# A change to a kernel

A Trainium2 kernel in raw Bass. Each change is traced through the code before it is run; then its result is given, and at the end why.

## The inputs

From the reference program:

~~~python
D_MODEL = 1024
BATCH = 1
SEQ = 512
DEPTH = 2
GRID_W = 64
CTX_LEN = 256
HEAD_DIM = 64
A_HEADS = 8
A_KV_HEADS = 2
B_HEADS = 8
WIN_R = 8
WIN_C = 16
C_HEADS = 4
C_DK = 128
C_DV = 128
CONV_K = 5
CHUNK = 64
Q_BLOCK = 128
D_FF = 4 * D_MODEL
N_BRANCH = 3
ROPE_BASE = 10000.0
EPS = 1e-6
A_Q = A_HEADS * HEAD_DIM
A_KV = A_KV_HEADS * HEAD_DIM
B_W = B_HEADS * HEAD_DIM
C_K = C_HEADS * C_DK
C_V = C_HEADS * C_DV
BRANCH_W = A_Q
IN_SPLITS = (A_Q, A_KV, A_KV, B_W, B_W, B_W, 2 * C_K + C_V, C_V, 2 * C_HEADS, 2 * C_HEADS, N_BRANCH * D_MODEL)
IN_OFFSETS = [int(o) for o in np.cumsum(IN_SPLITS)[:-1]]
N_IN = sum(IN_SPLITS)
F32 = jnp.float32
kernel_name = 'hybrid_dit_gqa_natten_gdelta'
_drawn_inputs = setup_inputs
def setup_inputs(seed: int = 0) -> dict:
    key = jax.random.key(seed)
    ks = jax.random.split(key, 24)
    def nrm(k, shape, scale):
        return scale * jax.random.normal(k, shape, F32)
    def gain(k, shape):
        return 1.0 + 0.02 * jax.random.normal(k, shape, F32)
    dt = jnp.exp(jax.random.uniform(ks[10], (DEPTH, 2, C_HEADS), F32, math.log(1e-3), math.log(1e-1)))
    return {
        'x': nrm(ks[0], (BATCH, SEQ, D_MODEL), 1.0),
        'c': nrm(ks[1], (BATCH, D_MODEL), 1.0),
        'ctx': nrm(ks[2], (BATCH, CTX_LEN, D_MODEL), 1.0),
        'c_ctx': nrm(ks[3], (D_MODEL,), 1.0),
        'w_mod': nrm(ks[4], (DEPTH, D_MODEL, 6 * D_MODEL), 0.5 * D_MODEL ** -0.5),
        'b_mod': nrm(ks[5], (DEPTH, 6 * D_MODEL), 0.01),
        'norm_mix': gain(ks[6], (DEPTH, D_MODEL)),
        'w_in': nrm(ks[7], (DEPTH, D_MODEL, N_IN), D_MODEL ** -0.5),
        'q_norm_a': gain(ks[8], (DEPTH, HEAD_DIM)),
        'k_norm_a': gain(ks[9], (DEPTH, HEAD_DIM)),
        'rpb_b': nrm(ks[11], (DEPTH, B_HEADS, 2 * WIN_R - 1, 2 * WIN_C - 1), 0.1),
        'conv_c': nrm(ks[12], (DEPTH, CONV_K, 2 * C_K + C_V), CONV_K ** -0.5),
        'a_log_c': jnp.log(jax.random.uniform(ks[13], (DEPTH, 2, C_HEADS), F32, 1.0, 16.0)),
        'dt_bias_c': dt + jnp.log(-jnp.expm1(-dt)),
        'o_norm_c': gain(ks[14], (DEPTH, C_DV)),
        'w_branch': nrm(ks[15], (DEPTH, N_BRANCH, BRANCH_W, D_MODEL), BRANCH_W ** -0.5),
        'w_out': nrm(ks[16], (DEPTH, D_MODEL, D_MODEL), D_MODEL ** -0.5),
        'norm_ffn': gain(ks[17], (DEPTH, D_MODEL)),
        'w_ffn1': nrm(ks[18], (DEPTH, D_MODEL, D_FF), D_MODEL ** -0.5),
        'w_ffn2': nrm(ks[19], (DEPTH, D_FF, D_MODEL), D_FF ** -0.5),
        'norm_final': gain(ks[20], (D_MODEL,)),
    }
def setup_inputs(seed=0):
    import zlib
    import numpy as np
    out = dict(_drawn_inputs(seed))
    spreads = {}
    factors = {'b_mod': 2.698,
     'norm_mix': 8.0,
     'q_norm_a': 8.0,
     'k_norm_a': 8.0,
     'rpb_b': 23.861,
     'o_norm_c': 8.0,
     'norm_ffn': 4.414,
     'norm_final': 8.768}
    for name, (base, spread) in spreads.items():
        noise = np.random.default_rng([zlib.crc32(name.encode()), seed]).standard_normal(out[name].shape)
        drawn = base * np.exp(spread * noise) if base else spread * noise
        out[name] = jnp.asarray(drawn.astype(out[name].dtype))
    for name, factor in factors.items():
        out[name] = (out[name] * factor).astype(out[name].dtype)
    return out
~~~

## The kernel

This version passes the check below. Parts that the changes do not touch are left out, as marked.

~~~python
from contextlib import ExitStack
import numpy as np
import concourse.bass as bass
from concourse import mybir
F32 = mybir.dt.float32
F32R = mybir.dt.float32r
ALU = mybir.AluOpType
ACT = mybir.ActivationFunctionType
AX = mybir.AxisListType
P = 128
D = 1024
KC = D // P
LAT, CTX = 512, 256
TOK = LAT + CTX
TT, LT = TOK // P, LAT // P
DEPTH = 2
GRID_W, ROWS = 64, LAT // 64
HD = 64
A_H, A_KV, B_H, C_H = 8, 2, 8, 4
WIN_R, WIN_C = 8, 16
CONV = 5
FF = 4 * D
EPS = 1e-6
NEG = -1e30
SCALE = HD ** -0.5
O_QA, O_KA, O_VA, O_QB, O_KB, O_VB, O_QKV, O_Z, O_BETA, O_A, O_GATE = (
    int(v) for v in np.cumsum([0, 512, 128, 128, 512, 512, 512, 1536, 512, 8, 8]))
SLOT = KC * P
NRAW, NSPL = 3, 3
# ... lines 30 to 36 stand in the diff
    i = np.arange(P)
    same = (i[:, None] // 64) == (i[None, :] // 64)
    c[:, C_ID:C_ID + P] = np.eye(P)
# ... lines 40 to 49 left out
    freq = (10000.0 ** (-np.arange(0, HD // 2, 2, dtype=np.float32) / np.float32(HD // 2))).astype(np.float32)
    pair = (i % HD) // 2
    pos = np.where((pair < 16)[:, None], (t // GRID_W)[None, :], (t % GRID_W)[None, :]).astype(np.float32)
# ... lines 53 to 63 stand in the diff
        self.sem = ctx.enter_context(nc.semaphore(name))
        self.n, self.book, self.name = 0, book, name
    def mark(self, *key, by=1):
        self.n += by
        self.book[(self.name,) + key] = self.n
        return self.sem, by
    def at(self, *key):
# ... lines 71 to 77 stand in the diff
            return ctx.enter_context(nc.sbuf_tensor(name, shape, F32))
        def sig(name):
            return Signal(nc, ctx, name, book)
# ... lines 81 to 83 left out
        cst = sb("cst", [P, C_N])
        pcols = sb("pcols", [P, 2, P])
        ccol = sb("ccol", [P, KC, 32])
# ... lines 87 to 93 stand in the diff
        R = sb("R", [P, RN])
        fh, fl = (nc.alloc_sbuf_tensor_at(n, [P, 2, GF, TOK], F32R, offset=r_at + 4 * o)
                  for n, o in (("fh", 0), ("fl", 2 * GF * TOK)))
        PS = [ctx.enter_context(nc.psum_tensor(f"ps{i}", [P, 1024], F32)) for i in range(4)]
        def r(at, *shape):
            n = int(np.prod(shape))
            v = R[:, at:at + n]
            if len(shape) == 2:
                v = v.rearrange("p (a b) -> p a b", a=shape[0])
            if len(shape) == 3:
                v = v.rearrange("p (a b c) -> p a b c", a=shape[0], b=shape[1])
            return v
        ident, ones, blk, rot = (cst[:, c:c + P] for c in (C_ID, C_ONE, C_BLK, C_ROT))
        oC, oA, oB = r(0, 4, TOK), r(3072, 4, TOK), r(6144, 4, TOK)
        S0 = 9216
# ... lines 109 to 115 left out
        U0 = 15360
# ... lines 117 to 132 left out
        abc = sb("abc", [P, 2, 8])
        qk = r(S0, 6, TOK)
        va = r(S0 + 4608, TT, 128)
# ... lines 136 to 151 stand in the diff
        NG = FF // P // GF
# ... lines 153 to 165 left out
        ps_full = [ctx.enter_context(nc.semaphore(f"ps_full{i}")) for i in range(4)]
        ps_free = [ctx.enter_context(nc.semaphore(f"ps_free{i}")) for i in range(4)]
        w_full = [ctx.enter_context(nc.semaphore(f"w_full{i}")) for i in range(NRAW)]
        params_in, cond_in, consts_in = sig("params_in"), sig("cond_in"), sig("consts_in")
# ... lines 170 to 176 stand in the diff
            n = turn["n"]
            turn["n"] += 1
            book[("ps",) + key] = n
            if n >= 4:
                pe.wait_ge(ps_free[n % 4], 2 * (n // 4))
            return PS[n % 4]
        def full(*key):
            n = book.get(("ps",) + key, 0) if book["final"] else 0
            return ps_full[n % 4], n // 4 + 1
        def filled(*key):
            return ps_full[book[("ps",) + key] % 4], 1
        def pair(*key):
            return PS[book.get(("ps",) + key, 0) % 4]
        def free(*key, by=2):
            return ps_free[book.get(("ps",) + key, 0) % 4], by
        def read(*key):
            n = book.get(("ps",) + key, 0) if book["final"] else 0
            return ps_free[n % 4], 2 * (n // 4 + 1)
# ... lines 195 to 202 stand in the diff
        c_order = [4, 5, 6, 7, 8, 9, 10, 11, 0, 1, 2, 3]
        def mod_slot(l, i):
            cb, kk = divmod(i, 4)
            src = a["w_mod"][l, :, 512 * cb:512 * cb + 512].rearrange("(p k) n -> p k n", k=KC)
# ... lines 207 to 245 left out
        where, counts = {}, [0] * NRAW
        order = []
# ... lines 248 to 267 left out
        def _(pe):
            turn["n"] = 0
            mm, tr = nc.tensor.matmul, nc.tensor.transpose
# ... lines 271 to 293 left out
            def modulation_columns(l, cb):
                pe.wait_ge(*read("mod", l, cb))
                ps = take(pe, "modT", l, cb)
                tr(ps[:, 0:P], mrow[:, :], ident).then_inc(*filled("modT", l, cb))
            def b_project(l, x):
                name, m = ("qb", "kb", "vb")[x // 4], x % 4
                key = (name if x < 8 else "vbT", l, m)
                project(key, weights(pe, l, name, m), TOK if l == 0 or x >= 4 else LAT)
# ... lines 302 to 348 stand in the diff
                    pe.wait_ge(*act_done.at("sq", l, which, k))
                    for t0, t1 in ((0, LAT), (LAT, TOK))[:1 if ntok == LAT else 2]:
                        last = mm(ps[:, t0:t1], ones, sq_n[:, k % 2, t0:t1], start=(k == 0), stop=(k == KC - 1))
                    if k < KC - 1:
                        last.then_inc(*pe_done.mark("ss", l, which, k))
                last.then_inc(*filled("ss", l, which))
            pe.wait_ge(*consts_in.at())
            for l in range(DEPTH):
# ... lines 357 to 415 left out
                for s in range(TT):
# ... lines 417 to 468 left out
                    for c in range(2):
# ... lines 470 to 483 left out
                        for d in range(2):
                            t, cc, n = tiles[d][s], (c if d == 0 else 1 - c), 2 * s + c
                            lo, hi = 64 * cc, 64 * cc + 64
                            S = state[:, n % 2, :, :]
# ... lines 488 to 519 left out
                for j in range(6):
# ... lines 521 to 525 left out
                    last.then_inc(*filled("ass", l, j))
                    b_project(l, 2 * j)
                    pe.wait_ge(*dve_done.at("qkn", l, j))
                    ps = take(pe, "rot", l, j)
# ... lines 530 to 537 stand in the diff
                    slot_read(l, "gate", x, "gate", l, x)
# ... lines 539 to 544 left out
                    last.then_inc(*filled("br", l, x))
# ... lines 546 to 568 left out
            tr(ps[:, 0:KC], prow[0:KC, :], ident[0:KC, 0:KC]).then_inc(*filled("params", DEPTH))
            norm(DEPTH, "fin", LAT)
            pe.wait_ge(*act_done.at("fin", KC - 1))
            for t in range(LT):
                ps = take(pe, "fin", t)
                for k in range(KC):
                    last = tr(ps[:, k * P:k * P + P], fin_T[:, k, t * P:t * P + P], ident)
# ... lines 576 to 607 stand in the diff
            for t in range(TT):
                src = a["x"][0, t * P:t * P + P, :] if t < LT else a["ctx"][0, (t - LT) * P:(t - LT) * P + P, :]
                sp.dma_start(r(S0 + 1024 * t, 1024), src).then_inc(*x_in[t].mark(by=16))
            for n, (l, name, i, kn, pieces, _) in enumerate(slots):
                if n >= NRAW:
                    before = slots[n - NRAW][:3]
                    if slots[n - NRAW][5]:
                        sp.wait_ge(*pool_done.at("wlo", *before))
# ... lines 616 to 628 left out
        def _(act):
# ... lines 630 to 668 left out
            for l in range(DEPTH):
# ... lines 670 to 728 left out
                for s in range(TT):
# ... lines 730 to 750 left out
                    for c in range(2):
                        for d in range(2):
                            n, lo = 2 * s + c, 64 * (c if d == 0 else 1 - c)
# ... lines 754 to 770 left out
                A(vraw[:, 0, :], pair("vaT", l)[:, 0:TOK], ACT.Copy).then_inc(*free("vaT", l))
                act.wait_ge(*full("va", l))
                A(flat(va), pair("va", l)[:, 0:TOK], ACT.Copy).then_inc(*free("va", l))
                act.wait_ge(*read("va", l))
                for j in range(6):
                    n = TOK if j >= 4 else nt
                    if j:
# ... lines 778 to 784 stand in the diff
                        n = TOK if x >= 4 else nt
# ... lines 786 to 799 stand in the diff
                    if x >= 2:
                        act.wait_ge(*dve_done.at("merge", l, x - 2))
                    A(gsig[:, x % 2, 0:nt], pair("gate", l, x)[:, 0:nt], ACT.Sigmoid).then_inc(*free("gate", l, x))
                for k in range(KC):
                    act.wait_ge(*dve_done.at("merge", l, 23))
                    A(hh[:, k, 0:nt], mT[:, k, 0:nt], ACT.Copy).then_inc(*act_done.mark("mhi", l, k))
# ... lines 806 to 829 left out
        def _(dve):
            V = nc.vector
            def norm(l, which, ntok):
# ... lines 833 to 838 left out
                for k in range(KC + 1):
# ... lines 840 to 847 left out
                    if k:
                        dve.wait_ge(*act_done.at("hhi", l, which, k - 1))
# ... lines 850 to 885 stand in the diff
                    dve.wait_ge(*full("modT", *((l, cb - 1) if cb else (0, 11))))
# ... lines 887 to 899 left out
            def norm_gain(l, w):
                dve.wait_ge(*read("modT", l, 6 * w + 3))
# ... lines 902 to 908 stand in the diff
# ... lines 909 to 921 left out
                W = TOK + 4
# ... lines 923 to 946 left out
                for p in range(15):
                    if p < 12:
# ... lines 949 to 952 left out
                        for q in range(CONV):
                            tap = pcol[:, R_CONV + 12 * q + j:R_CONV + 12 * q + j + 1]
                            if q == 0:
                                ins = V.tensor_scalar(cacc[:, j % 2, 0:W], craw[:, j % 2, 0:W], tap, None, ALU.mult)
                            else:
                                dve.wait_ge(*dve_done.at("tap", l, j, q - 1))
                                ins = V.scalar_tensor_tensor(out=cacc[:, j % 2, 0:W], in0=craw[:, j % 2, q:q + W],
# ... lines 960 to 985 left out
# ... lines 986 to 992 stand in the diff
# ... lines 993 to 1012 left out
                        V.tensor_tensor(pbuf[d], pbuf[d], p2buf[d], ALU.mult).then_inc(*dve_done.mark("A", l, s, d))
# ... lines 1014 to 1027 left out
                            V.tensor_tensor(flat(xbuf[d]), pair("X", l, s, d, i)[:, 0:512], flat(xbuf[d]), ALU.add)\
# ... lines 1029 to 1055 left out
                to = TT if l == 0 else LT
# ... lines 1057 to 1072 left out
                for j in range(6):
# ... lines 1074 to 1083 left out
                    dve.wait_ge(*pool_done.at("cos", l, j))
                    dve.wait_ge(*read("rot", l, j))
                    V.tensor_tensor(qk[:, j, 0:LAT], rtmp[:, 0, :], rtmp[:, 1, :], ALU.add)\
                        .then_inc(*dve_done.mark("rope", l, j))
                    for m in {4: (0,), 5: (1, 2, 3)}.get(j, ()):
                        dve.wait_ge(*full("vb", l, m))
# ... lines 1090 to 1097 stand in the diff
                    dve.wait_ge(*read("gate", l, x))
                    g, acc = gsig[:, x % 2, 0:nt], mT[:, dc, 0:nt]
                    V.tensor_tensor(g if n else acc, pair("br", l, x)[:, 0:nt], g, ALU.mult).then_inc(*free("br", l, x))
                    dve.wait_ge(*read("br", l, x))
                    if n:
                        V.tensor_tensor(acc, acc, g, ALU.add).then_inc(*dve_done.mark("merge", l, x))
# ... lines 1104 to 1138 left out
        def _(pool):
            G = nc.gpsimd
# ... lines 1141 to 1165 left out
            def split(l, name, i=0):
# ... lines 1167 to 1169 left out
                G.tensor_tensor(slot_view(wl, n % NSPL, l, name, i), w,
                                slot_view(wh, n % NSPL, l, name, i).bitcast(F32), ALU.subtract)\
                    .then_inc(*pool_done.mark("wlo", l, name, i))
            def normed(l, which, ntok):
                pool.wait_ge(*dve_done.at("rs", l, which))
                for k in range(KC):
                    if k >= 3:
                        pool.wait_ge(*(act_done.at("fin", k - 3) if which == "fin" else dve_done.at("h", l, which, k - 3)))
                    G.tensor_tensor(ht[:, k % 3, 0:ntok], xT[:, k, 0:ntok], rs_n[:, 0:ntok], ALU.mult)\
                        .then_inc(*pool_done.mark("hx", l, which, k))
            for l in range(DEPTH):
                load_params(l)
            for l in range(DEPTH):
                nt = TOK if l == 0 else LAT
                if l:
                    pool.wait_ge(*dve_done.at("g", l - 1))
                for u, name in enumerate(("a_log_c", "dt_bias_c")):
                    pool.dma_start(abc[:, u, :], a[name][l].rearrange("(a d) h -> a (d h)", a=1).to_broadcast([P, 8]))\
                        .then_inc(*abc_in.mark(l, by=16))
# ... lines 1189 to 1193 left out
                pool.wait_ge(*pool_done.at("hx", l, "mix", KC - 1))
                pool.dma_start(x_store, R[:, XT0:RN]).then_inc(*spilled.mark(l, by=16))
                split(l, "ba")
# ... lines 1197 to 1215 stand in the diff
# ... lines 1216 to 1255 left out
                to = TT if l == 0 else LT
# ... lines 1257 to 1269 left out
                for j in range(6):
                    pool.wait_ge(*dve_done.at("qkn", l, j))
                    if j:
                        pool.wait_ge(*dve_done.at("rope", l, j - 1))
                    G.tensor_tensor(rtmp[:, 1, :], qk[:, j, 0:LAT], cst[:, C_COS:C_COS + LAT], ALU.mult)\
                        .then_inc(*pool_done.mark("cos", l, j))
                    for x in (2 * j + 2, 2 * j + 3):
                        if x < 12:
# ... lines 1278 to 1302 stand in the diff
                for i in range(8):
# ... lines 1304 to 1315 left out
_INS = ["x", "c", "ctx", "c_ctx", "w_mod", "b_mod", "norm_mix", "w_in", "q_norm_a", "k_norm_a", "rpb_b", "conv_c",
        "a_log_c", "dt_bias_c", "o_norm_c", "w_branch", "w_out", "norm_ffn", "w_ffn1", "w_ffn2", "norm_final"]
# ... lines 1318 to 1327 stand in the diff
    arrays = {k: np.ascontiguousarray(inputs[k]) for k in _INS}
    arrays["consts"] = constants()
    book = {"final": False}
# ... lines 1331 to 1336 left out
~~~

## The check

Each version is built for the chip and then run in the instruction-level simulator with its race detector on. The run must end, and the outputs must be finite and agree with the reference within bounds. A version can fail by a data race, a semaphore race, a deadlock, NaN or inf, wrong values, a read of memory that it has not written, or a refusal by the build. The simulator fills memory that was never written with NaN and refuses most reads of bytes that still belong to an earlier tile.

## Change 1, to the kernel above

~~~diff
--- before.py
+++ after.py
@@ -30,7 +30,7 @@
 GF = 4
 C_ID, C_ONE, C_BLK, C_ROT, C_UI, C_LI, C_US, C_LS, C_COS, C_SIN, C_MASK = (
     int(v) for v in np.cumsum([0, P, P, P, P, P, P, P, P, LAT, LAT]))
-C_N = C_MASK + GRID_W
+C_N = C_MASK + 3 * 32
 R_BMOD, R_MIX, R_FFN, R_CONV, R_ONORM, R_QN, R_KN, R_FIN = 0, 48, 56, 64, 124, 125, 126, 127
 def constants():
     c = np.zeros((P, C_N), np.float32)
@@ -53,11 +53,13 @@
     ang = pos * freq[pair % 16][:, None]
     c[:, C_COS:C_COS + LAT] = np.cos(ang)
     c[:, C_SIN:C_SIN + LAT] = np.sin(ang)
-    col = i % GRID_W
-    c0 = np.clip(col - WIN_C // 2, 0, GRID_W - WIN_C)
-    kc = np.arange(GRID_W)
-    inside = (kc[None, :] >= c0[:, None]) & (kc[None, :] < c0[:, None] + WIN_C)
-    c[:, C_MASK:C_MASK + GRID_W] = np.where(inside, 0.0, NEG)
+    half = i // 64
+    for pat, (q0, k0) in enumerate(((2, 1), (0, 0), (6, 4))):
+        col = 8 * (q0 + half) + i % 8
+        c0 = np.clip(col - WIN_C // 2, 0, GRID_W - WIN_C)
+        kcol = np.repeat(8 * (k0 + np.arange(4)), 8) + np.tile(np.arange(8), 4)
+        inside = (kcol[None, :] >= c0[:, None]) & (kcol[None, :] < c0[:, None] + WIN_C)
+        c[:, C_MASK + 32 * pat:C_MASK + 32 * pat + 32] = np.where(inside, 0.0, NEG)
     return c
 class Signal:
     def __init__(self, nc, ctx, name, book):
@@ -71,7 +73,7 @@
         if self.book["final"]:
             return self.sem, self.book[(self.name,) + key]
         return self.sem, 1
-def program(nc, a, out, scratch, toeplitz, x_store, book):
+def program(nc, a, out, x_store, book):
     book["final"] = book.get("final", False)
     with ExitStack() as ctx:
         def sb(name, shape):
@@ -87,7 +89,7 @@
         modcs = sb("modcs", [P, 2, 48, 2])
         gains = sb("gains", [P, 2, 2, KC, 2])
         small = sb("small", [P, 64])
-        eps = sb("eps", [P, 1])
+        eps = sb("eps", [P, 2])
         XT0, RN = 21504, 27648
         r_at = nc.sbuf_base if not callable(nc.sbuf_base) else nc.sbuf_base()
         r_at = (r_at + 31) // 32 * 32
@@ -136,16 +138,18 @@
         asq, arr = r(6144, TOK), r(6144 + TOK, TOK)
         rtmp = r(6144 + 2 * TOK, 2, LAT)
         qB, kB, vB = r(S0 + 5376, 4, TOK), r(S0 + 8448, 4, TOK), r(S0 + 11520, TT, 512)
-        prob = r(S0 + 14592, 2, TOK)
-        probT = r(S0 + 16128, 3, TT, P)
-        ebias = r(S0, 2, 14, GRID_W)
-        stat = sb("stat", [P, 2, 4])
+        vS = r(S0 + 14592, 3, 512)
+        vraw = r(S0 + 16128, 2, TOK)
+        prob = {"A": [r(6144 + 2 * TOK * b, 2, TOK) for b in range(2)],
+                "B": [r(S0 + 16128 + 1024 * b, 2, 512) for b in range(2)]}
+        probT = {"A": r(S0 + 16128, 2, TT, P), "B": r(S0 + 3584, 2, 4, P)}
+        ebias = r(S0, 4, 3, 256)
+        eraw = r(S0 + 3072, 2, 8, 32)
+        stat = sb("stat", [P, 4, 4])
         mT = r(S0, KC, TOK)
         gsig = r(S0 + 6144, 2, TOK)
-        vraw = prob
         prow = sb("prow", [P, P])
         craw_c = sb("craw_c", [P, 2, KC])
-        bpad = R[0:B_H * 15, U0 + 10240:U0 + 10240 + 127]
         mrow = sb("mrow", [P, P])
         tiles = ([4, 5, 0, 1, 2, 3], [5, 4, 3, 2, 1, 0])
         masks = {k: cst[:, c:c + P] for k, c in (("UI", C_UI), ("LI", C_LI), ("US", C_US), ("LS", C_LS))}
@@ -170,7 +174,7 @@
         spilled, x_back = sig("spilled"), sig("x_back")
         x_in = [sig(f"x_in{t}") for t in range(TT)]
         act_done, dve_done, pool_done, pe_done = sig("act_done"), sig("dve_done"), sig("pool_done"), sig("pe_done")
-        abc_in, rpb_in, pad_out, skew_out, out_done, e_in = (sig(n) for n in ("abc_in", "rpb_in", "pad_out", "skew_out", "out_done", "e_in"))
+        abc_in, out_done, e_in = (sig(n) for n in ("abc_in", "out_done", "e_in"))
         block = ctx.enter_context(nc.Block())
         turn = {"n": 0, "w": 0}
         def take(pe, *key):
@@ -195,8 +199,14 @@
         def read_first(*key):
             sem, n = read(*key)
             return sem, n - 1
-        def att_items(l):
-            return [(h, t) for h in range(A_H) for t in range(TT if l == 0 else LT)]
+        def att_pairs(l):
+            return [(br, hp, t) for br in "AB" for hp in range(A_H // 2) for t in range(TT if l == 0 else LT)]
+        def key_tiles(br, t):
+            return 2 if t >= LT else (TT if br == "A" else 4)
+        def score_ps(l, p):
+            return (PS[0], PS[1]) if att_pairs(l)[p][0] == "A" else (PS[p % 2][:, 0:512], PS[p % 2][:, 512:1024])
+        def by_window(v):
+            return v.rearrange("p (r g c) -> p g r c", r=8, g=8)
         w_in = a["w_in"]
         def cols(w, l, c0, n=P, r0=0, rn=KC):
             return w[l, r0 * P:(r0 + rn) * P, c0:c0 + n].rearrange("(k p) n -> p k n", p=P)
@@ -302,47 +312,82 @@
                 slot_read(l, name, m, *key)
                 if x >= 9:
                     turn_values(("vb", l, m - 1), vraw[:, (m - 1) % 2, :], read("vbT", l, m - 1), vB)
+                    turn_shifted(l, m - 1)
             def turn_values(key, src, i, into):
                 pe.wait_ge(*i)
                 ps = take(pe, *key)
                 for t in range(TT):
                     last = tr(ps[:, t * P:t * P + P], src[:, t * P:t * P + P], ident)
                 last.then_inc(*filled(*key))
-            def attention(l, br):
-                q, k, v = (qk, qk, va) if br == "A" else (qB, kB, vB)
-                work = att_items(l)
-                for i in range(len(work) + 4):
-                    if i < len(work):
-                        h, t = work[i]
-                        if i == 0:
-                            pe.wait_ge(*(dve_done.at("rope", l, 5) if br == "A" else read("kb", l, 3)))
-                            pe.wait_ge(*(read("va", l) if br == "A" else read("vb", l, 3)))
-                        lo = HD * (h % 2)
-                        kc = 4 + h // 4 if br == "A" else h // 2
-                        qs = q[lo:lo + HD, h // 2, t * P:t * P + P]
-                        ps = take(pe, "S", br, l, i)
-                        if t < LT:
-                            mm(ps[:, 0:LAT], qs, k[lo:lo + HD, kc, 0:LAT], start=True, stop=True)
-                            last = mm(ps[:, LAT:TOK], qs, k[lo:lo + HD, kc, LAT:TOK], start=True, stop=True)
+            def turn_shifted(l, m):
+                ps = take(pe, "vbs", l, m)
+                for i in range(3):
+                    last = tr(ps[:, i * P:i * P + P], vraw[:, m % 2, 64 + i * P:64 + i * P + P], ident)
+                last.then_inc(*filled("vbs", l, m))
+            def attention(l):
+                work = att_pairs(l)
+                for i in range(4):
+                    pe.wait_ge(ps_free[i], 2 * ((turn["n"] - i + 3) // 4))
+                for p in range(len(work) + 2):
+                    if p < len(work):
+                        br, hp, t = work[p]
+                        if p == 0:
+                            pe.wait_ge(*dve_done.at("rope", l, 5))
+                            pe.wait_ge(*read("va", l))
+                        if (br, hp, t) == ("B", 0, 0):
+                            pe.wait_ge(*read("kb", l, 3))
+                            pe.wait_ge(*read("vb", l, 3))
+                            pe.wait_ge(*read("vbs", l, 3))
+                        back = 1 if br == "A" or work[p - 1][0] == "A" else 2
+                        if p:
+                            pe.wait_ge(*act_done.at("exp", l, p - back, 1))
+                        ps = score_ps(l, p)
+                        ctx = (LAT, TOK)
+                        if t >= LT:
+                            runs = ((0, ctx),)
+                        elif br == "A":
+                            runs = ((0, (0, LAT)), (LAT, ctx))
                         else:
-                            last = mm(ps[:, 0:CTX], qs, k[lo:lo + HD, kc, LAT:TOK], start=True, stop=True)
-                        last.then_inc(*filled("S", br, l, i))
-                    if i >= 2:
-                        ps = take(pe, "T", br, l, i - 2)
-                        if i >= 4:
-                            h, t = work[i - 4]
-                            b0 = 0 if t < LT else LT
-                            c0 = HD * (h // 4 if br == "A" else h)
-                            pe.wait_ge(*read("T", br, l, i - 4))
-                            for b in range(b0, TT):
-                                last = mm(ps[0:HD, TOK:TOK + P], v[:, b, c0:c0 + HD], probT[:, (i - 4) % 3, b - b0, :],
-                                          start=(b == b0), stop=(b == TT - 1))
-                        if i - 2 < len(work):
-                            nk = TT if work[i - 2][1] < LT else TT - LT
-                            pe.wait_ge(*dve_done.at("prob", br, l, i - 2))
+                            w0 = (0, 64, 192, 256)[t]
+                            runs = ((0, (w0, w0 + 256)), (256, ctx))
+                        for c0, (n0, n1) in runs:
+                            for u in range(2):
+                                lo = HD * u
+                                q, k = (qk[:, hp, :], qk[:, 4 + hp // 2, :]) if br == "A" else (qB[:, hp, :], kB[:, hp, :])
+                                last = mm(ps[u][:, c0:c0 + n1 - n0], q[lo:lo + HD, t * P:t * P + P], k[lo:lo + HD, n0:n1],
+                                          start=True, stop=True)
+                        last.then_inc(*pe_done.mark("S", l, p))
+                    if p >= 2:
+                        br, hp, t = work[p - 2]
+                        nk = key_tiles(br, t)
+                        pe.wait_ge(*act_done.at("probT", l, p - 2))
+                        pe.wait_ge(*dve_done.at("probT", l, p - 2))
+                        if p >= 3:
+                            pe.wait_ge(*act_done.at("o", l, p - 3))
+                        if br == "A":
+                            vt = [va[:, b, :] for b in range(TT - nk, TT)]
+                        else:
+                            vt = [vB[:, 4, :], vB[:, 5, :]]
+                            if t < LT:
+                                vt = [(vB[:, 0, :], vB[:, 1, :]), (vS[:, 0, :], vS[:, 1, :]),
+                                      (vS[:, 1, :], vS[:, 2, :]), (vB[:, 2, :], vB[:, 3, :])][t] + tuple(vt)
+                        for b in range(nk):
+                            for u in range(2):
+                                c0 = HD * (hp // 2 if br == "A" else 2 * hp + u)
+                                last = mm(PS[3][HD * u:HD * u + HD, 512:512 + P], vt[b][:, c0:c0 + HD],
+                                          probT[br][:, u, b, :], start=(b == 0), stop=(b == nk - 1))
+                        last.then_inc(*pe_done.mark("O", l, p - 2))
+                    if 1 <= p <= len(work):
+                        br, hp, t = work[p - 1]
+                        nk = key_tiles(br, t)
+                        for u in range(2):
+                            pe.wait_ge(*pool_done.at("prob", l, p - 1, u))
                             for b in range(nk):
-                                last = tr(ps[:, b * P:b * P + P], prob[:, i % 2, b * P:b * P + P], ident)
-                        last.then_inc(*filled("T", br, l, i - 2))
+                                to = PS[2][:, 512 * u + P * b:512 * u + P * b + P] if b < 4 else \
+                                    PS[3][:, 256 * u + P * (b - 4):256 * u + P * (b - 4) + P]
+                                last = tr(to, prob[br][(p - 1) % 2][:, u, b * P:b * P + P], ident)
+                            last.then_inc(*pe_done.mark("T", l, p - 1, u))
+                pe.wait_ge(*act_done.at("o", l, len(work) - 1))
             def norm(l, which, ntok):
                 ps = take(pe, "ss", l, which)
                 for k in range(KC):
@@ -530,8 +575,8 @@
                     mm(ps[:, 0:LAT], rot, qk[:, j, 0:LAT], start=True, stop=True).then_inc(*filled("rot", l, j))
                     b_project(l, 2 * j + 1)
                 turn_values(("vb", l, 3), vraw[:, 1, :], read("vbT", l, 3), vB)
-                attention(l, "A")
-                attention(l, "B")
+                turn_shifted(l, 3)
+                attention(l)
                 nt = TOK if l == 0 else LAT
                 for x in range(24):
                     project(("gate", l, x), weights(pe, l, "gate", x), nt)
@@ -576,32 +621,44 @@
                 last.then_inc(*filled("fin", t))
         def spans(n):
             return ((0, LAT, 0), (LAT, TOK, 1))[:1 if n == LAT else 2]
-        def attention(eng, l, br):
-            work = att_items(l)
-            o = oA if br == "A" else oB
-            for i in range(len(work) + 4):
-                if i < len(work):
-                    n = TOK if work[i][1] < LT else CTX
-                    eng.wait_ge(*dve_done.at("nm", br, l, i))
-                    if i >= 2:
-                        eng.wait_ge(*full("T", br, l, i - 2))
-                    nc.scalar.activation(prob[:, i % 2, 0:n], pair("S", br, l, i)[:, 0:n], ACT.Exp, scale=SCALE,
-                                         bias=stat[:, i % 2, 1:2], accum_out=stat[:, i % 2, 2:3])\
-                        .then_inc(*free("S", br, l, i))
-                if i >= 2:
-                    j = i - 2
-                    eng.wait_ge(*full("T", br, l, j))
-                    if i >= 4:
-                        h, t = work[i - 4]
-                        lo = HD * (h % 2)
-                        nc.scalar.activation(o[lo:lo + HD, h // 2, t * P:t * P + P],
-                                             pair("T", br, l, j)[0:HD, TOK:TOK + P], ACT.Copy)\
-                            .then_inc(*free("T", br, l, j, by=1 if j < len(work) else 2))
-                    if j < len(work):
-                        nb = TT if work[j][1] < LT else TT - LT
-                        nc.scalar.activation(probT[:, j % 3, 0:nb, :],
-                                             pair("T", br, l, j)[:, 0:nb * P].rearrange("p (b n) -> p b n", b=nb),
-                                             ACT.Copy).then_inc(*free("T", br, l, j, by=1 if i >= 4 else 2))
+        def attention_scalar(eng, l):
+            work = att_pairs(l)
+            for p in range(len(work) + 2):
+                if p < len(work):
+                    br, hp, t = work[p]
+                    n = key_tiles(br, t) * P
+                    for u in range(2):
+                        eng.wait_ge(*dve_done.at("max", l, p, u))
+                        if p >= 2:
+                            eng.wait_ge(*pe_done.at("T", l, p - 2, u))
+                        sl = 2 * (p % 2) + u
+                        nc.scalar.activation(prob[br][p % 2][:, u, 0:n], score_ps(l, p)[u][:, 0:n], ACT.Exp,
+                                             bias=stat[:, sl, 0:1], accum_out=stat[:, sl, 2:3])\
+                            .then_inc(*act_done.mark("exp", l, p, u))
+                if p >= 2:
+                    br, hp, t = work[p - 2]
+                    eng.wait_ge(*pe_done.at("O", l, p - 2))
+                    if br == "A" or t >= LT:
+                        o = (oA if br == "A" else oB)[:, hp, t * P:t * P + P]
+                        ps = PS[3][:, 512:512 + P]
+                    else:
+                        o = by_window(oB[:, hp, 0:LAT])[:, 2 * t:2 * t + 2, :, :]
+                        ps = PS[3][:, 512:512 + P].rearrange("p (g r c) -> p g r c", g=2, r=8)
+                    nc.scalar.activation(o, ps, ACT.Copy).then_inc(*act_done.mark("o", l, p - 2))
+                if 1 <= p <= len(work):
+                    br, hp, t = work[p - 1]
+                    nk = key_tiles(br, t)
+                    eng.wait_ge(*pe_done.at("T", l, p - 1, 0))
+                    if p >= 2:
+                        eng.wait_ge(*pe_done.at("O", l, p - 2))
+                    nb = min(nk, 4)
+                    ins = nc.scalar.activation(probT[br][:, 0, 0:nb, :],
+                                               PS[2][:, 0:nb * P].rearrange("p (b n) -> p b n", b=nb), ACT.Copy)
+                    if nk > 4:
+                        eng.wait_ge(*pe_done.at("T", l, p - 1, 1))
+                        ins = nc.scalar.activation(probT[br][:, :, 4:6, :],
+                                                   PS[3][:, 0:512].rearrange("p (u b n) -> p u b n", u=2, b=2), ACT.Copy)
+                    ins.then_inc(*act_done.mark("probT", l, p - 1))
         @block.sync
         def _(sp):
             sp.dma_start(cst[:, :], a["consts"]).then_inc(*consts_in.mark(by=16))
@@ -778,7 +835,8 @@
                         act.wait_ge(*dve_done.at("qkn", l, j - 1))
                     A(asq[:, 0:n], qk[:, j, 0:n], ACT.Square).then_inc(*act_done.mark("asq", l, j))
                     act.wait_ge(*full("ass", l, j))
-                    A(arr[:, 0:n], pair("ass", l, j)[:, 0:n], ACT.Sqrt, scale=1.0 / HD, bias=eps[:, 0:1])\
+                    A(arr[:, 0:n], pair("ass", l, j)[:, 0:n], ACT.Sqrt, scale=1.0 if j < 4 else 1.0 / HD,
+                      bias=eps[:, 1:2] if j < 4 else eps[:, 0:1])\
                         .then_inc(*free("ass", l, j))
                     for x in (2 * j, 2 * j + 1):
                         name, m = ("qb", "kb", "vb")[x // 4], x % 4
@@ -786,14 +844,23 @@
                         high(l, name, m)
                         if x < 8:
                             act.wait_ge(*full(name, l, m))
-                            A((qB, kB)[x // 4][:, m, 0:n], pair(name, l, m)[:, 0:n], ACT.Copy).then_inc(*free(name, l, m))
+                            dst, sc = (qB, kB)[x // 4][:, m, :], (SCALE, 1.0)[x // 4]
+                            A(by_window(dst[:, 0:LAT]).rearrange("p g r c -> p r g c"),
+                              pair(name, l, m)[:, 0:LAT].rearrange("p (r g c) -> p r g c", r=8, g=8), ACT.Copy, scale=sc)\
+                                .then_inc(*free(name, l, m, by=2 if n == LAT else 1))
+                            if n == TOK:
+                                A(dst[:, LAT:TOK], pair(name, l, m)[:, LAT:TOK], ACT.Copy, scale=sc)\
+                                    .then_inc(*free(name, l, m, by=1))
                         else:
                             act.wait_ge(*full("vbT", l, m))
                             if m >= 2:
-                                act.wait_ge(*full("vb", l, m - 2))
-                            A(vraw[:, m % 2, :], pair("vbT", l, m)[:, 0:TOK], ACT.Copy).then_inc(*free("vbT", l, m))
-                attention(act, l, "A")
-                attention(act, l, "B")
+                                act.wait_ge(*full("vbs", l, m - 2))
+                            A(by_window(vraw[:, m % 2, 0:LAT]).rearrange("p g r c -> p r g c"),
+                              pair("vbT", l, m)[:, 0:LAT].rearrange("p (r g c) -> p r g c", r=8, g=8), ACT.Copy)\
+                                .then_inc(*free("vbT", l, m, by=1))
+                            A(vraw[:, m % 2, LAT:TOK], pair("vbT", l, m)[:, LAT:TOK], ACT.Copy)\
+                                .then_inc(*free("vbT", l, m, by=1))
+                attention_scalar(act, l)
                 for x in range(24):
                     high(l, "gate", x)
                     act.wait_ge(*full("gate", l, x))
@@ -850,36 +917,39 @@
                         V.tensor_tensor(hl[:, k - 1, 0:ntok], ht[:, (k - 1) % 3, 0:ntok],
                                         hh[:, k - 1, 0:ntok].bitcast(F32), ALU.subtract)\
                             .then_inc(*dve_done.mark("h", l, which, k - 1))
-            def attention(l, br):
-                work = att_items(l)
-                o = oA if br == "A" else oB
-                for i in range(len(work) + 1):
-                    if i < len(work):
-                        h, t = work[i]
-                        n = TOK if t < LT else CTX
-                        dve.wait_ge(*full("S", br, l, i))
-                        ps = pair("S", br, l, i)
-                        if br == "B" and t < LT:
-                            dve.wait_ge(*pool_done.at("E", l, h))
-                            V.tensor_tensor(ps[:, 0:LAT], ps[:, 0:LAT],
-                                            ebias[:, h % 2, 6 - 2 * t + 0:14 - 2 * t, :].rearrange("p a b -> p (a b)"),
-                                            ALU.add).then_inc(*dve_done.mark("bias", l, i))
-                            dve.wait_ge(*dve_done.at("bias", l, i))
-                        if i >= 2:
-                            dve.wait_ge(*read("S", br, l, i - 2))
-                        V.tensor_reduce(stat[:, i % 2, 0:1], ps[:, 0:n], AX.X, ALU.max, negate=True)\
-                            .then_inc(*dve_done.mark("max", br, l, i))
-                        dve.wait_ge(*dve_done.at("max", br, l, i))
-                        V.tensor_scalar(stat[:, i % 2, 1:2], stat[:, i % 2, 0:1], SCALE, None, ALU.mult)\
-                            .then_inc(*dve_done.mark("nm", br, l, i))
-                    if 1 <= i <= len(work):
-                        j = i - 1
-                        n = TOK if work[j][1] < LT else CTX
-                        dve.wait_ge(*read("S", br, l, j))
-                        V.reciprocal(stat[:, j % 2, 3:4], stat[:, j % 2, 2:3]).then_inc(*dve_done.mark("rsum", br, l, j))
-                        dve.wait_ge(*dve_done.at("rsum", br, l, j))
-                        V.tensor_scalar(prob[:, j % 2, 0:n], prob[:, j % 2, 0:n], stat[:, j % 2, 3:4], None, ALU.mult)\
-                            .then_inc(*dve_done.mark("prob", br, l, j))
+            def attention(l):
+                work = att_pairs(l)
+                for p in range(len(work) + 1):
+                    if p < len(work):
+                        br, hp, t = work[p]
+                        n = key_tiles(br, t) * P
+                        dve.wait_ge(*pe_done.at("S", l, p))
+                        for u in range(2):
+                            ps, sl = score_ps(l, p)[u], 2 * (p % 2) + u
+                            if br == "B" and t < LT:
+                                h = 2 * hp + u
+                                dve.wait_ge(*pool_done.at("E", l, h))
+                                V.tensor_tensor(ps[:, 0:256], ps[:, 0:256], ebias[:, h % 4, (1, 0, 0, 2)[t], :], ALU.add)\
+                                    .then_inc(*dve_done.mark("bias", l, p, u))
+                                dve.wait_ge(*dve_done.at("bias", l, p, u))
+                            if p >= 2:
+                                dve.wait_ge(*act_done.at("exp", l, p - 2, u))
+                            V.tensor_reduce(stat[:, sl, 0:1], ps[:, 0:n], AX.X, ALU.max, negate=True)\
+                                .then_inc(*dve_done.mark("max", l, p, u))
+                        for u in range(2):
+                            sl = 2 * (p % 2) + u
+                            dve.wait_ge(*act_done.at("exp", l, p, u))
+                            if p >= 2:
+                                dve.wait_ge(*pool_done.at("prob", l, p - 2, u))
+                            V.reciprocal(stat[:, sl, 3:4], stat[:, sl, 2:3]).then_inc(*dve_done.mark("rsum", l, p, u))
+                    if p >= 1:
+                        br, hp, t = work[p - 1]
+                        nb = min(key_tiles(br, t), 4)
+                        dve.wait_ge(*pe_done.at("T", l, p - 1, 1))
+                        if p >= 2:
+                            dve.wait_ge(*pe_done.at("O", l, p - 2))
+                        V.tensor_copy(probT[br][:, 1, 0:nb, :], PS[2][:, 512:512 + nb * P].rearrange("p (b n) -> p b n", b=nb))\
+                            .then_inc(*dve_done.mark("probT", l, p - 1))
             def modulation(l, cb):
                 dve.wait_ge(*full("mod", l, cb))
                 if (l, cb) != (0, 0):
@@ -902,7 +972,8 @@
                 V.scalar_tensor_tensor(out=gains[:, l, w, :, :], in0=modcs[:, l, 24 * w + 8:24 * w + 16, :], scalar=1.0,
                                        in1=along(pcols[:, l, R_MIX + 8 * w:R_MIX + 8 * w + 8], 2),
                                        op0=ALU.add, op1=ALU.mult).then_inc(*dve_done.mark("gain", l, w))
-            V.memset(eps[:, :], EPS).then_inc(*dve_done.mark("eps"))
+            V.memset(eps[:, 0:1], EPS)
+            V.memset(eps[:, 1:2], HD * EPS).then_inc(*dve_done.mark("eps"))
             V.memset(ccol[:, :, :], 0.0).then_inc(*dve_done.mark("ccol0"))
             for l in range(DEPTH):
                 nt = TOK if l == 0 else LAT
@@ -986,7 +1057,6 @@
                 dve.wait_ge(*act_done.at("gex0", l))
                 V.tensor_tensor(gex[:, :, 0, :], gex[:, :, 0, :], bg[:, :, 0:8], ALU.mult)\
                     .then_inc(*dve_done.mark("gb", l))
-                dve.wait_ge(*pad_out.at(l))
                 V.memset(state[:, 0, :, :], 0.0).then_inc(*dve_done.mark("S0", l))
                 seen = set()
                 filler, turned = iter(later_mods), None
@@ -1090,8 +1160,11 @@
                         V.tensor_copy(vB[:, :, m * P:m * P + P],
                                       pair("vb", l, m)[:, 0:TOK].rearrange("p (t n) -> p t n", t=TT))\
                             .then_inc(*free("vb", l, m))
-                attention(l, "A")
-                attention(l, "B")
+                        dve.wait_ge(*full("vbs", l, m))
+                        V.tensor_copy(vS[:, :, m * P:m * P + P],
+                                      pair("vbs", l, m)[:, 0:3 * P].rearrange("p (t n) -> p t n", t=3))\
+                            .then_inc(*free("vbs", l, m))
+                attention(l)
                 for x in range(24):
                     dc, n = divmod(x, 3)
                     dve.wait_ge(*full("br", l, x))
@@ -1197,19 +1270,6 @@
                 for p in range(2, 12):
                     split(l, "c", c_order[p])
                 pool.wait_ge(*spilled.at(l))
-                if l:
-                    pool.wait_ge(*e_in.at(l - 1, B_H - 1))
-                G.memset(bpad[:, :], 0.0).then_inc(*pool_done.mark("bpad0", l))
-                pool.wait_ge(*pool_done.at("bpad0", l))
-                pool.dma_start(bpad[:, 48:79], a["rpb_b"][l].rearrange("h r c -> (h r) c"))\
-                    .then_inc(*rpb_in.mark(l, by=16))
-                pool.wait_ge(*rpb_in.at(l))
-                G.tensor_scalar(bpad[:, :], bpad[:, :], 1.0 / SCALE, None, ALU.mult).then_inc(*pool_done.mark("bpad", l))
-                pool.wait_ge(*pool_done.at("bpad", l))
-                pool.dma_start(scratch.rearrange("(r c) -> r c", c=127), bpad[:, :]).then_inc(*pad_out.mark(l, by=16))
-                pool.wait_ge(*pad_out.at(l))
-                skew = bass.AP(scratch.tensor, 63, [[127, B_H * 15], [-1, GRID_W], [1, GRID_W]])
-                pool.dma_start(toeplitz, skew).then_inc(*skew_out.mark(l, by=16))
                 for s in range(TT):
                     for d in range(2):
                         t = tiles[d][s]
@@ -1278,25 +1338,49 @@
                             split(l, ("qb", "kb", "vb")[x // 4], x % 4)
                 for i in range(2):
                     split(l, "gate", i)
-                pool.wait_ge(*skew_out.at(l))
-                per = LT if l else TT
+                work = att_pairs(l)
+                per, na = len(work) // 8, len(work) // 2
+                def bias_load(h):
+                    if h >= 2:
+                        pool.wait_ge(*pool_done.at("E", l, h - 2))
+                    for u in range(2):
+                        for rr in range(8):
+                            src = bass.AP(a["rpb_b"].tensor, ((l * B_H + h) * 15 + 7 - rr) * 31 + 7, [[-1, 8], [31, 8], [1, 24]])
+                            pool.dma_start(eraw[64 * u + 8 * rr:64 * u + 8 * rr + 8, h % 2, :, 8 * u:8 * u + 24], src)\
+                                .then_inc(*e_in.mark(l, h, by=16))
                 def bias(h):
-                    if h >= 2:
-                        pool.wait_ge(*read("S", "B", l, per * (h - 1) - 1))
-                    elif h == 0:
-                        pool.wait_ge(*full("S", "A", l, per * A_H - 1))
+                    pool.wait_ge(*e_in.at(l, h))
+                    if h >= 4:
+                        pool.wait_ge(*dve_done.at("bias", l, na + per * (h // 2 - 2) + LT - 1, h % 2))
+                    raw = eraw[:, h % 2, :, :].rearrange("p r (g c) -> p g r c", g=4)
+                    for pat, (g0, r0, n) in enumerate(((0, 0, 4), (0, 1, 3), (1, 0, 3))):
+                        m = cst[:, C_MASK + 32 * pat:C_MASK + 32 * pat + 32].rearrange("p (g c) -> p g c", g=4)
+                        e = ebias[:, h % 4, pat, :].rearrange("p (g r c) -> p g r c", g=4, r=8)
+                        mb = m[:, g0:g0 + n, :].unsqueeze(2).to_broadcast([P, n, 8, 8])
+                        ins = G.tensor_tensor(e[:, g0:g0 + n, :, :], raw[:, r0:r0 + n, :, :], mb, ALU.add)
+                    ins.then_inc(*pool_done.mark("E", l, h))
+                for p in range(len(work)):
+                    br, hp, t = work[p]
                     for u in range(2):
-                        src = toeplitz[15 * h + 1 - u:15 * h + 15 - u].rearrange("j c k -> c j k")
-                        pool.dma_start(ebias[u * 64:u * 64 + 64, h % 2, :, :], src).then_inc(*e_in.mark(l, h, by=16))
-                    pool.wait_ge(*e_in.at(l, h))
-                    e = ebias[:, h % 2, :, :]
-                    G.tensor_tensor(e, e, cst[:, C_MASK:C_MASK + GRID_W].unsqueeze(1).to_broadcast([P, 14, GRID_W]), ALU.add)\
-                        .then_inc(*pool_done.mark("E", l, h))
-                for h in range(2):
-                    bias(h)
-                for h in range(2, B_H):
-                    bias(h)
-                pool.wait_ge(*full("T", "B", l, per * B_H + 1))
+                        n, sl = key_tiles(br, t) * P, 2 * (p % 2) + u
+                        pool.wait_ge(*dve_done.at("rsum", l, p, u))
+                        G.tensor_scalar(prob[br][p % 2][:, u, 0:n], prob[br][p % 2][:, u, 0:n], stat[:, sl, 3:4], None,
+                                        ALU.mult).then_inc(*pool_done.mark("prob", l, p, u))
+                    if p == na - 1:
+                        pool.wait_ge(*pe_done.at("S", l, na - 1))
+                        G.memset(ebias[:, :, 1, 192:256], NEG)
+                        G.memset(ebias[:, :, 2, 0:64], NEG)
+                        G.memset(eraw[:, :, :, :], 0.0).then_inc(*pool_done.mark("eraw0", l))
+                        pool.wait_ge(*pool_done.at("eraw0", l))
+                        for h in range(2):
+                            bias_load(h)
+                        for h in range(2):
+                            bias(h)
+                    if br == "B" and hp < 3 and t in (0, 1):
+                        bias_load(2 * hp + 2 + t)
+                    if br == "B" and hp < 3 and t in (2, 3):
+                        bias(2 * hp + t)
+                pool.wait_ge(*pe_done.at("O", l, len(work) - 1))
                 pool.dma_start(R[:, XT0:RN], x_store).then_inc(*x_back.mark(l, by=16))
                 for i in range(2, 24):
                     split(l, "gate", i)
@@ -1318,10 +1402,8 @@
 def build(nc, arrays, book):
     a = {k: nc.dram_tensor(f"in_{k}", v.shape, F32, kind="ExternalInput").ap() for k, v in arrays.items()}
     out = nc.dram_tensor("out_0", (1, LAT, D), F32, kind="ExternalOutput").ap()
-    scratch = nc.dram_tensor("bias_pad", (B_H * 15 * 127,), F32, kind="Internal").ap()
-    toeplitz = nc.dram_tensor("bias_skewed", (B_H * 15, GRID_W, GRID_W), F32, kind="Internal").ap()
     x_store = nc.dram_tensor("x_store", (P, KC * TOK), F32, kind="Internal").ap()
-    program(nc, a, out, scratch, toeplitz, x_store, book)
+    program(nc, a, out, x_store, book)
 def kernel(**inputs):
     import concourse.bacc as _bacc
     from concourse.bass_utils import run_bass_kernel_spmd as _run
~~~

### Trace

1. The hunks in order.
   - Constants: `C_N` grows by 32 columns and becomes three 32-wide masks.
   - `program` drops `scratch` and `toeplitz`; `eps` has two columns.
   - Buffers: `vS`, `vraw`, `prob`, `probT`, `ebias`, `eraw` and `stat` are laid out anew; `bpad` goes.
   - Signals: `rpb_in`, `pad_out` and `skew_out` go, `e_in` stays.
   - Helpers: `att_pairs`, `key_tiles`, `score_ps`, `by_window`.
   - PE: `turn_shifted`, and one `attention(l)` using fixed PSUM tensors.
   - ScalarE: `attention_scalar`, the q scale, window-ordered copies.
   - VectorE: new `attention`, two `eps` memsets, the `pad_out` wait removed, a `vS` copy.
   - Pool: the padding path is removed; `bias_load`, `bias` and the probability scaling are added.
   - `build` drops two DRAM tensors.

2. Mask and scale. For window tiles 0 to 3, `w0` is 0, 64, 192, 256, and the patterns are 1, 0, 0, 2. In 8-column groups the key starts are 0, 1, 3, 4. Pattern 0 has q0=2, k0=1; tile 2 has q0=4, k0=3, the same shift. The clip does not act for columns 16 to 47, so sharing pattern 0 is sound. Multiplying the norm's square root by 8 (`scale=1.0`, `HD * EPS`) divides q by 8, which is SCALE. The values close.

3. PSUM in branch A. Scores use PS[0] and PS[1], and `S(p)` waits for `exp(p-1,1)`. T(p-1) writes PS[2] and PS[3][:,0:512]; before it, `O(p-2)` has waited for both `probT` marks of p-2. O writes PS[3][:,512:640], another bank, on different quadrants for u=0 and u=1, so one start flag does not clear the other's bits. The Trainium skill's PSUM page puts the zero region at bank × written quadrants. O(p-2) waits for `o(p-3)`. Closed.

4. PSUM from A to B at l=0: there are 48 pairs and na=24. S(24) uses PS[0] after `exp(23,1)`. S(25) uses PS[1] with `back` 2, also `exp(23,1)`, which finished reading PS[1]. S(26) waits for exp(24,1). Closed.

5. Values path: `vraw[m%2]` is rewritten for m=2 after `full("vbs", l, 0)`. PE issues `vb` and then `vbs`, so both readers are past. The two ScalarE copies contribute one to `free` each, making 2. The q copy gives 2 when n is LAT, or 1+1. Counts close.

6. Does `bias_load` stay in bounds? The tensor row is 7-rr, then eight rows up to 14-rr; the column is 7-c up to 30-c, inside 31. The destination columns are 8u to 8u+24, inside 32. `eraw` is zeroed first, and its remaining eight columns therefore hold zeros. In `bias`, patterns 1 and 2 leave one 64-column group that the NEG memsets filled. All bytes are written before use.

7. What does each wait on `e_in` count? `bias_load(h)` issues 2 × 8 = 16 DMAs, each `.then_inc(*e_in.mark(l, h, by=16))`, so 256 per head. For l=0 the book holds `e_in.at(0,0)` = 256 and `e_in.at(0,1)` = 512. At p = 23 Pool runs

   `for h in range(2): bias_load(h)`, then `for h in range(2): bias(h)`.

   All 32 DMAs are in flight before the first `pool.wait_ge(*e_in.at(l, h))` at 256. `bias_load(1)` has no wait on head 0, because `if h >= 2` guards its only one.

8. Can head 1's increments meet the wait for 256? Each DMA gives its 16 as single +1 writes from engines that finish independently. The Trainium skill's DMA page says that with two in-flight DMAs on one semaphore, a wait meant for the first can pass through the later one's increments, and that same-queue DMAs are not ordered in completion. So 256 can include head 1's completions while a block of head 0 is missing. The old code issued one head's two DMAs and waited for them before the next head, so no such overlap existed there. Issuing from one Pool queue does not close the question.

9. The later trips repeat it. At hp=0, t=0 `bias_load(2)` runs, at t=1 `bias_load(3)`; at t=2 `bias(2)` waits for 768 with head 3's 256 possibly in flight. The same holds for heads 4/5 and 6/7. The following read of `eraw[:, 0]` by `bias(0)` can also meet a landing DMA.

10. Do the B buffers collide with A's? `prob["B"][0]` is r(S0+16128, 2, 512), offsets 16128 to 17152. `probT["A"]` is r(S0+16128, 2, 6, 128), offsets 16128 to 17664. They share bytes. ScalarE step p=24 issues exp(24) into `prob["B"][0]`, then copies T(23) into `probT["A"][:,0,0:2]`, offsets 16128 to 16384, over exp(24).

11. Is anything ordering this? exp(24,0) waits for max(24,0) and T(22,0). PE issues O(22), which reads `probT["A"]`, after S(24), and exp(24) does not wait for it. Pool's scaling of `prob["B"][0]` waits for rsum(24), which does not include ScalarE's probT(23). So two accesses are unordered, a data race, and the contents would be wrong besides. It needs E(0), because max(24) waits for `pool_done.at("E", l, 0)`; it follows Pool's wait at 256.

12. The removed `pad_out` wait stood before `V.memset(state...)` and carried the spill's completion too. The place of `state` and other spill waits are in left-out lines; nothing is rested on that.

13. Other new items. The `eps` memsets share a VectorE queue, strict FIFO, with the mark on the second. Pool's new compute touches only SBUF: `prob`, `stat`, `ebias`, `eraw` and the masks in `cst`. Space: `stat` grows by 32 bytes, constants by 128, `eps` by 4; small. Lock-up: PE T(p-1) needs Pool's prob, which needs rsum, which needs exp, which needs S(p-1), already issued. DVE bias(24) needs E(0), which needs S(23) only. No cycle appears.

14. Ranking: the shared `e_in` count is met at Pool's p=23, ahead of exp(24), on which the buffer overlap depends. Both are structural. The expectation is a semaphore race on `e_in`, with the `prob["B"]`/`probT["A"]` data race as the alternative if same-queue increments are accepted.

Verdict before the run: it fails with a semaphore race (chance of passing: 3 in 100).

### Result

The version was refused by the build.

~~~text
ValueError: I-27823: neuron-cc cannot compile the DMA traced at kernel.py:1349. Its source access pattern on in_rpb_b is [[-1, 8], [31, 8], [1, 24]] ([step, count] in elements, after Bass reshaped it to match the other side), starting at element 224. Dim 0 has a step of -1, and only a later dim may step backwards through DRAM. Issue one DMA for each step of dim 0, or copy in forward order and reorder afterwards (a matmul with a flipped identity reverses the partitions of finite values).
  line 1417, in kernel: r = _run(nc, [{f"in_{k}": v for k, v in arrays.items()}], core_ids=[0])
~~~

## Trying a fix

The message refuses a DMA whose source on `in_rpb_b` begins `[-1, 8]`, at element 224. In `bias_load`, l = h = rr = 0 gives 7 × 31 + 7 = 224, and the added `bass.AP` maps the eight destination partitions to descending columns. Dim 0 must be those partitions, so all sixteen loads per head break the rule. A repair can reverse columns in a later dim first. One DRAM copy, `[[31, 240], [-1, 8], [1, 24]]`, does so for both layers, ending at element 7439 of 7440; loads then step forward by 24. Single-partition DMAs would need 128 per head. Steps 7 to 11 hold too: here head parities get separate `e_in` counts, and `prob["B"]` leaves the live `probT["A"]`.

~~~diff
--- before.py
+++ after.py
@@ -74,5 +74,5 @@
             return self.sem, self.book[(self.name,) + key]
         return self.sem, 1
-def program(nc, a, out, x_store, book):
+def program(nc, a, out, windows, x_store, book):
     book["final"] = book.get("final", False)
     with ExitStack() as ctx:
@@ -142,6 +142,6 @@
         vraw = r(S0 + 16128, 2, TOK)
         prob = {"A": [r(6144 + 2 * TOK * b, 2, TOK) for b in range(2)],
-                "B": [r(S0 + 16128 + 1024 * b, 2, 512) for b in range(2)]}
-        probT = {"A": r(S0 + 16128, 2, TT, P), "B": r(S0 + 3584, 2, 4, P)}
+                "B": [r(S0 + at, 2, 512) for at in (3584, 17152)]}
+        probT = {"A": r(S0 + 16128, 2, TT, P), "B": r(S0 + 16128, 2, 4, P)}
         ebias = r(S0, 4, 3, 256)
         eraw = r(S0 + 3072, 2, 8, 32)
@@ -175,5 +175,6 @@
         x_in = [sig(f"x_in{t}") for t in range(TT)]
         act_done, dve_done, pool_done, pe_done = sig("act_done"), sig("dve_done"), sig("pool_done"), sig("pe_done")
-        abc_in, out_done, e_in = (sig(n) for n in ("abc_in", "out_done", "e_in"))
+        abc_in, out_done, skew_out = (sig(n) for n in ("abc_in", "out_done", "skew_out"))
+        e_in = [sig(f"e_in{i}") for i in range(2)]
         block = ctx.enter_context(nc.Block())
         turn = {"n": 0, "w": 0}
@@ -632,4 +633,6 @@
                         if p >= 2:
                             eng.wait_ge(*pe_done.at("T", l, p - 2, u))
+                        if p == len(work) // 2 + 1:
+                            eng.wait_ge(*pe_done.at("O", l, p - 2))
                         sl = 2 * (p % 2) + u
                         nc.scalar.activation(prob[br][p % 2][:, u, 0:n], score_ps(l, p)[u][:, 0:n], ACT.Exp,
@@ -1253,4 +1256,6 @@
             for l in range(DEPTH):
                 load_params(l)
+            pool.dma_start(windows, bass.AP(a["rpb_b"].tensor, 7, [[31, DEPTH * B_H * 15], [-1, 8], [1, 24]]))\
+                .then_inc(*skew_out.mark(by=16))
             for l in range(DEPTH):
                 nt = TOK if l == 0 else LAT
@@ -1346,9 +1351,10 @@
                     for u in range(2):
                         for rr in range(8):
-                            src = bass.AP(a["rpb_b"].tensor, ((l * B_H + h) * 15 + 7 - rr) * 31 + 7, [[-1, 8], [31, 8], [1, 24]])
+                            r0 = (l * B_H + h) * 15 + 7 - rr
+                            src = windows[r0:r0 + 8].rearrange("r c x -> c r x")
                             pool.dma_start(eraw[64 * u + 8 * rr:64 * u + 8 * rr + 8, h % 2, :, 8 * u:8 * u + 24], src)\
-                                .then_inc(*e_in.mark(l, h, by=16))
+                                .then_inc(*e_in[h % 2].mark(l, h, by=16))
                 def bias(h):
-                    pool.wait_ge(*e_in.at(l, h))
+                    pool.wait_ge(*e_in[h % 2].at(l, h))
                     if h >= 4:
                         pool.wait_ge(*dve_done.at("bias", l, na + per * (h // 2 - 2) + LT - 1, h % 2))
@@ -1373,4 +1379,5 @@
                         G.memset(eraw[:, :, :, :], 0.0).then_inc(*pool_done.mark("eraw0", l))
                         pool.wait_ge(*pool_done.at("eraw0", l))
+                        pool.wait_ge(*skew_out.at())
                         for h in range(2):
                             bias_load(h)
@@ -1403,6 +1410,7 @@
     a = {k: nc.dram_tensor(f"in_{k}", v.shape, F32, kind="ExternalInput").ap() for k, v in arrays.items()}
     out = nc.dram_tensor("out_0", (1, LAT, D), F32, kind="ExternalOutput").ap()
+    windows = nc.dram_tensor("bias_windows", (DEPTH * B_H * 15, 8, 24), F32, kind="Internal").ap()
     x_store = nc.dram_tensor("x_store", (P, KC * TOK), F32, kind="Internal").ap()
-    program(nc, a, out, x_store, book)
+    program(nc, a, out, windows, x_store, book)
 def kernel(**inputs):
     import concourse.bacc as _bacc
~~~

The backward step becomes a middle dim, as in the old skew copy, and every load steps forward. Each parity count holds 256 per head, and the next load on it follows its wait. `prob["B"][0]` takes dead `qk` space; `probT["B"]` already waits for `O(na-1)`, and exp(na+1) now does. That O needs only probT(na-1) and o(na-2), so no cycle appears. No SBUF is added. The main remaining risk is the removed `pad_out` wait and the left-out place of `state`. Chance of passing: 70 in 100.

The patched version gave wrong values.

~~~text
output 0 (1, 512, 1024): relative error 3.776e-01 (under 2e-2 is asked for); farthest at (0, 55, 641): 21.126646041870117 for -11.59533405303955
~~~

### A second try, on top of the first

The run shows that the refusal is gone; with it out of the way a value fault shows: relative error 3.776e-01 against 2e-2. `by_window(v)` reads v as (r g c) and presents [g, r, c]. In the q/k and value copies, `.rearrange("p g r c -> p r g c")` turns that view back to raster order, and the source has the same order, so `qB`, `kB` and `vraw` stay in raster order. Scores, masks, `vS` and the `oB` write all expect element 64g + 8r + c. Tile 0 thus pairs two grid rows of queries with four rows of keys under a column-window bias. Without the rearrange, the helper's first two axes serve as [r, g], at 64g + 8r + c. Both copies need that; `oB` reverses the order correctly, so the helper itself must stay.

~~~diff
--- before.py
+++ after.py
@@ -849,5 +849,5 @@
                             act.wait_ge(*full(name, l, m))
                             dst, sc = (qB, kB)[x // 4][:, m, :], (SCALE, 1.0)[x // 4]
-                            A(by_window(dst[:, 0:LAT]).rearrange("p g r c -> p r g c"),
+                            A(by_window(dst[:, 0:LAT]),
                               pair(name, l, m)[:, 0:LAT].rearrange("p (r g c) -> p r g c", r=8, g=8), ACT.Copy, scale=sc)\
                                 .then_inc(*free(name, l, m, by=2 if n == LAT else 1))
@@ -859,5 +859,5 @@
                             if m >= 2:
                                 act.wait_ge(*full("vbs", l, m - 2))
-                            A(by_window(vraw[:, m % 2, 0:LAT]).rearrange("p g r c -> p r g c"),
+                            A(by_window(vraw[:, m % 2, 0:LAT]),
                               pair("vbT", l, m)[:, 0:LAT].rearrange("p (r g c) -> p r g c", r=8, g=8), ACT.Copy)\
                                 .then_inc(*free("vbT", l, m, by=1))
~~~

Grid row r, group g, column c now lands at 64g + 8r + c for queries, keys and values, matching the `w0` slices, the three bias patterns, `vS` and the inverse write into `oB`. All shapes remain 8 × 8 × 8, and bytes covered, waits and counts are unchanged, so no race or space risk is added. A second value slip could still hide in a left-out line, but recounting the bias columns, masks and softmax scale finds none. Chance of passing: 90 in 100.

The patched version passed the check.

The run confirms that the window-order edit removed the wrong values and that the whole patch passes; it was not run on a chip. It cures the refusal and the value fault for the check. The parity counts and moved buffers were not tested alone. It gives up part of the removal of DRAM scratch, since `bias_windows` returns one tensor, and it adds an ordering: the exponentials of pair na+1 wait for `O(na-1)`. The feared `pad_out` risk raised no report, but the place of `state` stands in left-out lines, so the printed code does not settle it.

## Why change 1 failed

Two rules decide this case. The first is the build's own, printed in its message: a DMA's DRAM source may step backwards in a later dim, but not in dim 0. The starting kernel kept to it, because its skew copy carried the backward step in dim 1, between two DRAM tensors, with no SBUF partitions to claim dim 0.

The second is the arithmetic of `rearrange`, and the runs showed it once the build accepted the program. A copy changes the order in memory only if its two sides name the same logical element at different offsets. Permuting a view and then permuting it back leaves each element at its raster offset, however the helper is named. Before the change, queries, keys and values stayed in raster order and the output was written in raster order, so no conversion was needed. The change made the consumers windowed while its copies did not convert.

On a chip. The build refuses this version, so no program exists and nothing reaches a chip.

The trace in hindsight. Step 6 is the first miss. It asked "Does `bias_load` stay in bounds?" and worked out the columns "7-c up to 30-c", so it had the descending start in hand. It never asked whether a leading step of -1 is allowed. Printing the pattern beside the removed skew pattern shows the -1 moving from dim 1 to dim 0, and the message states the rule.

Steps 1, 2 and 5 are the second miss. Step 1 called the ScalarE copies "window-ordered", step 2 ended with "The values close", and step 5 counted the increments of the copies without their offsets. Following one element settles it: grid row 1, column 0 is token 64, which window order puts at offset 8, but the copy wrote it back to 64.

Step 14 ranked run-time faults without testing the new DMA source against the build.

Step 13 says that E(0) "needs S(23) only", which is too narrow. In Pool's program, `bias(0)` also follows the scaling of pair 23, which waits for `rsum` of pair 23, and it waits for `e_in`. VectorE issues that `rsum` before the bias of pair 24, so this adds no cycle.

Steps 7 to 9 count correctly, but that failure was not run alone. In the patched version each head parity has its own `e_in`, and head h loads only after `E` of head h - 2.

Steps 10 and 11 also hold on the printed code, and were not run alone. In the patched version `prob["B"]` starts at 3584 and 17152 past `S0`. The second still shares 17152 to 17664 with `probT["A"]`, and the added wait on `O` of pair p - 2 covers it.

To carry over. When a change adds a hand-built DRAM access pattern to a DMA, check the sign of each step and which dim carries it, as well as the bounds: in this build a backward step was refused on dim 0 of the source. When a change moves data to a new order, follow one element's offset through the copy and into its consumer; a balanced count of increments says nothing about layout.
